# A change to a kernel

A Trainium2 kernel in raw Bass. Each change is traced through the code before it is run; then its result is given, and at the end why.

## The inputs

From the reference program:

~~~python
D_MODEL = 1024
BATCH = 1
SEQ = 512
DEPTH = 1
MIX_WIDTH = D_MODEL
HEAD_DIM = 64
NSA_HEADS = 8
NSA_KV_GROUPS = 2
HEADS_PER_GROUP = NSA_HEADS // NSA_KV_GROUPS
NSA_WIDTH = NSA_HEADS * HEAD_DIM
KV_WIDTH = NSA_KV_GROUPS * HEAD_DIM
CONV_WIDTH = MIX_WIDTH - NSA_WIDTH
CONV_GROUPS = CONV_WIDTH // HEAD_DIM
CONV_K = 3
CMP_STRIDE = 16
CMP_BLOCK = 2 * CMP_STRIDE
CMP_HIDDEN = 128
SLC_BLOCK = 64
SLC_TOPK = 8
WINDOW = 256
Q_BLOCK = 64
FORCE_BONUS = 1.0e4
N_BUCKETS = 32
MAX_DISTANCE = 128
MEM_HEADS = 4
MEM_HEAD_DIM = 64
MEM_WIDTH = MEM_HEADS * MEM_HEAD_DIM
MEM_LEN = 256
FFN_HIDDEN = -(-8 * D_MODEL // (3 * 256)) * 256
RMS_EPS = 1e-6
NEG_INF = -1e30
IN_SIZES = (NSA_WIDTH,) + (KV_WIDTH,) * 6 + (3 * NSA_HEADS,) + (CONV_WIDTH,) * 3
IN_WIDTH = sum(IN_SIZES)
IN_SPLITS = tuple(int(s) for s in np.cumsum(IN_SIZES)[:-1])
CHUNK = 64
LEFT_CHUNKS = 8
A_HEADS = 8
A_HEAD_DIM = 64
A_WIDTH = A_HEADS * A_HEAD_DIM
REL_CLIP = 128
B_HEADS = 4
B_HEAD_DIM = 128
def setup_inputs(seed=0):
    out = dict(first_inputs(seed))
    for name, value in second_inputs(seed + 1).items():
        if name != "x":
            out[name + "_2"] = value
    return out
def setup_inputs(seed=0):
    import zlib
    import numpy as np
    out = dict(_drawn_inputs(seed))
    spreads = {}
    factors = {'b_ada_2': 6.157,
     'norm1_g_2': 8.0,
     'conv_w_2': 4.907,
     'conv_b_2': 64.0,
     'b_igate_2': 64.0,
     'b_fgate_2': 5.329,
     'rel_bias_2': 8.0,
     'mlstm_norm_g_2': 22.005,
     'norm2_g_2': 8.0,
     'final_g_2': 7.875}
    for name, (base, spread) in spreads.items():
        noise = np.random.default_rng([zlib.crc32(name.encode()), seed]).standard_normal(out[name].shape)
        drawn = base * np.exp(spread * noise) if base else spread * noise
        out[name] = __import__('jax').numpy.asarray(drawn.astype(out[name].dtype))
    for name, factor in factors.items():
        out[name] = (out[name] * factor).astype(out[name].dtype)
    return out
~~~

## The kernel

This version passes the check below. Parts that the changes do not touch are left out, as marked.

~~~python
from contextlib import ExitStack
import math
import numpy as np
import concourse.bass as bass
from concourse import mybir
F32 = mybir.dt.float32
F32R = mybir.dt.float32r
U32 = mybir.dt.uint32
ALU = mybir.AluOpType
ACT = mybir.ActivationFunctionType
AX = mybir.AxisListType
P = 128
T = 512
NT = T // P
D = 1024
KD = D // P
NH, HD = 8, 64
# ... lines 18 to 161 left out
def build(nc, weights, x_in, mem_in, smalls_in, consts_in, sel_in, win_in, cmp_in, band_in, out):
    ctx = ExitStack()
    with ctx:
        def sb(name, shape, dt=F32):
            return ctx.enter_context(nc.sbuf_tensor(name, shape, dt))
        def sem(name):
            return ctx.enter_context(nc.semaphore(name))
# ... lines 169 to 178 left out
        rms = sb("rms", [P, T])
        full = sb("full", [P, T])
        rstd = sb("rstd", [P, T])
        mod = sb("mod", [P, 48])
        condT = sb("condT", [P, 8])
        gmod = sb("gmod", [P, 16])
        eps = sb("eps", [P, 2])
        tiny = sb("tiny", [P, 1])
# ... lines 187 to 209 left out
        o_tok = at(15376, NT, T)
# ... lines 211 to 219 left out
        o_mean = at(27860, 2, NT)
# ... lines 221 to 260 left out
        den = at(28160, 64)
# ... lines 262 to 297 left out
        bank = [ctx.enter_context(nc.psum_tensor(f"bank{n}", [P, T], F32)) for n in range(6)]
        wide = ctx.enter_context(nc.psum_tensor("bank6_and_7", [P, 2 * T], F32))
# ... lines 300 to 305 left out
        def sm(name, k=0, n=1, rows=P):
            a = SMALL[name][0] + k
            return small[0:rows, a:a + n]
# ... lines 309 to 325 left out
        low_ready = sem("low_ready")
# ... lines 327 to 333 stand in the diff
        evac_dve = sem("evacuated_by_dve")
        act_chain = sem("act_chain")
        dve_chain = sem("dve_chain")
# ... lines 337 to 348 left out
        o_square = sem("o_square")
# ... lines 350 to 356 stand in the diff
        o_turned = sem("o_turned")
# ... lines 358 to 370 left out
        eps_set = sem("eps_set")
        x3_ready = sem("x3_ready")
        cond_ready = sem("cond_ready")
        ada_done = sem("ada_done")
        conv2_acc = sem("conv2_acc")
        conv2_ready = sem("conv2_ready")
        ones_ready = sem("ones_ready")
        rows_ln = sem("rows_ln")
# ... lines 379 to 386 left out
        lqk_ready = sem("lqk_ready")
# ... lines 388 to 394 stand in the diff
        keys_loaded = sem("keys_loaded")
# ... lines 396 to 443 left out
        assert tiles_ == KINDS.count("S")
# ... lines 445 to 465 left out
        for idx in range(len(NORMS)):
# ... lines 467 to 474 left out
        U_WIN, U_SEL, U_MEM, U_BAND = 0, 32, 64, 80
        G_WIN, G_CMP, G_SEL, G_MEM, G_BAND, GROUPS = 0, 4, 8, 12, 16, 20
        S_BANK = (0, 1, 6, 7)
        def nsa_unit(i):
            return i // NH, (i % NH) // 2 + 4 * (i % 2)
        def win_blocks(i):
# ... lines 481 to 580 left out
        def _(pool):
            flat_biases = [b.rearrange("p a b -> p (a b)")[:, n:n + D] for b in (bias_win, bias_sel)
                           for n in range(0, NH * b.shape[2], D)]
# ... lines 584 to 588 left out
            def add_square(idx, k):
                n = norm_base[idx] + k
                pool.wait_ge(sq_ready, n + 1)
                sum_ = square_sum_in(idx)
# ... lines 593 to 599 stand in the diff
                nc.gpsimd.tensor_tensor(sum_, before, sq[:, n % 2, :], ALU.add).then_inc(sq_summed, 1)
            count = 0
            for n, kind in enumerate(KINDS):
# ... lines 603 to 612 left out
                for idx, name in POOLED.items():
                    for k in range(1, KD - 1):
                        if tile_of[first[name] + k] + 2 == count:
# ... lines 616 to 622 stand in the diff
                        nc.gpsimd.tensor_tensor(xT[:, k, :], xT[:, k, :], yF[:, k, :], ALU.add).then_inc(ff_added, 1)
            def split_low(e):
# ... lines 625 to 645 left out
        def _(act_e):
            a = nc.scalar
            def link(ins, n=[0]):
                n[0] += 1
                ins.then_inc(act_chain, 1)
                act_e.wait_ge(act_chain, n[0])
# ... lines 652 to 656 left out
            def square(idx, k, src, free=T):
# ... lines 658 to 660 left out
                a.activation(sq[:, n % 2, 0:free], src(k), ACT.Square).then_inc(sq_ready, 1)
            def root(idx, width, free=T):
# ... lines 663 to 678 stand in the diff
                    if k == 0 and name == "wd":
                        act_e.wait_ge(ada_done, 6)
# ... lines 681 to 685 left out
            def high(name, k, dst, free=T, shift=None):
                n = split_base[name] + k
                act_e.wait_ge(full_ready, full_base[name] + k + 1)
                if shift is not None:
                    a.activation(dst, whole(n)[:, 0:free], ACT.Identity, bias=shift(k)).then_inc(high_ready, 1)
                    return
                a.activation(dst, whole(n)[:, 0:free], ACT.Copy).then_inc(high_ready, 1)
            def raw_high(idx, k, gain):
                a.activation(h_split[:, 0, k, :], xT[:, k, :], ACT.Copy, scale=gain(k)).then_inc(high_ready, 1)
            def highs(name, dst, free=T, shift=None):
                for k in range(split_count[name]):
                    high(name, k, dst[:, 0, k, :], free, shift)
            split_tiles = [n for n, kind in enumerate(KINDS) if kind == "S"]
# ... lines 699 to 715 left out
            def take(j, dst, func=ACT.Copy, scale=1.0, m=P, n=T, bias=0.0):
                weight_high(j)
                act_e.wait_ge(proj_done, j + 1)
                return a.activation(dst, bank[bank_of[j]][0:m, 0:n], func, scale=scale, bias=bias).then_inc(evac_act, 1)
            def exponential(u0, i, blocks, col):
                u, w = u0 + i, P * blocks(i)
                act_e.wait_ge(logits_ready, u + 1)
                a.activation(prob[:, u % 4, 0:w], prob[:, u % 4, 0:w], ACT.Exp, scale=-1.0,
                             bias=least[:, col(i):col(i) + 1],
                             accum_out=total[:, col(i):col(i) + 1]).then_inc(prob_ready, 1)
            def softmax(u0, units, blocks, col, after=None, begun=0):
                for pair in range(units // 2 + 1):
                    for half in range(2):
                        i = 2 * pair + half
# ... lines 730 to 732 left out
                        if i >= 0:
# ... lines 734 to 737 left out
                            a.activation(probT[:, u % 2, 0:w], bank[2 + u % 2][:, 0:w],
# ... lines 739 to 744 stand in the diff
            for k in range(KD):
                act_e.wait_ge(x_loaded[k], 16)
                raw_high(0, k, lambda k: sm("norm0", k))
# ... lines 748 to 751 left out
            act_e.dma_start(bias_sel, sel_in.rearrange("p (a b) -> p a b", a=NH)).then_inc(bias_loaded, 16)
            act_e.dma_start(bias_win, win_in.rearrange("p (a b) -> p a b", a=NH)).then_inc(bias_loaded, 16)
            act_e.dma_start(bias_cmp, cmp_in.rearrange("p (a b c) -> p a b c", a=NH, b=NT)).then_inc(bias_loaded, 16)
# ... lines 755 to 770 left out
            a.activation(hid_four[:, :, :, 0:NCMP], turned_hid[:, 2:4].unsqueeze(2).to_broadcast([P, 2, 4, NCMP]),
# ... lines 772 to 782 left out
                weight_high(j + k)
# ... lines 784 to 789 stand in the diff
            weight_high(j, ahead=0)
# ... lines 791 to 793 left out
            win_col = lambda i: i // NH * NH + nsa_unit(i)[1]
            for i in range(2):
                exponential(U_WIN, i, win_blocks, win_col)
            act_e.wait_ge(rcol_ready, 1)
            for t in range(NT):
# ... lines 799 to 804 stand in the diff
                act_e.wait_ge(cmp_shifted, t + 1)
                a.activation(prob[:, t, 0:256], prob[:, t, 0:256], ACT.Exp, scale=-1.0).then_inc(cmp_prob, 1)
# ... lines 807 to 813 left out
            def square_rows(t):
                act_e.wait_ge(head_out, G_SEL + t + 1)
                wait(act_e, o_square, t)
                a.activation(sq[:, 0, :], o_tok[:, t, :], ACT.Square,
                             accum_out=o_mean[:, 0, t:t + 1]).then_inc(o_square, 1)
            def beside_selected(pair):
                if pair % 3 == 0 and pair // 3 - 1 in range(4):
                    high(1, pair // 3 - 1, conv_split[:, pair // 3 - 1, 1, :])
                if pair % 4 == 0 and pair >= 8:
# ... lines 823 to 834 stand in the diff
                a.activation(merged[:, 0, c, :], bank[(6, 7, 2, 3)[c]][:, :], ACT.Copy,
                             scale=sm("gn_nsa", c)).then_inc(o_high, 1)
# ... lines 837 to 851 left out
            def split_and_square(k):
                before_(k)
                raw_high(4, k, lambda k: sm("norm2", k))
# ... lines 855 to 862 left out
            root(4, D)
# ... lines 864 to 870 stand in the diff
                act_e.wait_ge(normed, plain_norms[5] + k + 1)
                raw_high(6, k, lambda k: sm("norm4", k))
                square(6, k, lambda k: xT[:, k, :])
            root(6, D)
            a.activation(condT[:, :], sm("cond", 0, 8), ACT.Silu).then_inc(cond_ready, 1)
            cast_upto(tile_of[first["ffn"]] + 3)
            for m in range(KF):
# ... lines 878 to 881 left out
                weight_high(j + 1)
# ... lines 883 to 895 stand in the diff
                (ff_added, BY_POOL.index(k) + 1) if k in BY_POOL else (normed, plain_norms[7] + k + 1)))
            weight_high(first["cv2"])
            highs(8, h_split, shift=lambda k: mod[:, k:k + 1])
            def conv2_silu(k):
                act_e.wait_ge(conv2_acc, k + 1)
                a.activation(cv2[:, k, :], conv_acc[:, k % 2, :], ACT.Silu,
                             bias=sm("conv_b2", k)).then_inc(conv2_ready, 1)
# ... lines 903 to 906 left out
            take(first["if"], row_i, ACT.Identity, m=BH, bias=sm("b_if", 0, 1, BH))
# ... lines 908 to 913 stand in the diff
                weight_high(j)
# ... lines 915 to 920 left out
            link(a.activation(row_a, row_a, ACT.Exp, scale=-1.0))
            a.activation(row_a, row_a, ACT.Ln, bias=eps[0:BH, 1:2]).then_inc(rows_ln, 1)
            for t in range(NT):
                take(first["va"] + t, va[:, t, :])
                if t == 0:
                    act_e.wait_ge(rows_m, 1)
                    a.activation(row_f, row_f, ACT.Exp, scale=-1.0).then_inc(rows_exp, 1)
# ... lines 928 to 933 left out
            def decay(i):
# ... lines 935 to 940 left out
                last = a.activation(wdec[:, i % 2, 0:P], wdiag[:, i % 2, :], ACT.Exp, scale=-1.0, bias=b_s)
                if w > P:
                    last = a.activation(wdec[:, i % 2, P:w], mrow[h % 2][:, (s + 1) * P:T], ACT.Exp,
                                        scale=-1.0, bias=b_s)
                last.then_inc(decay_ready, 1)
            for n in range(12):
                if n < 4:
                    take(first["og"] + n, sig_o[:, n, :])
                elif n < 11:
                    take(first["qk2"] + n - 4, qk2[:, n - 4, :], scale=QS if n < 8 else 1.0)
# ... lines 951 to 960 left out
                if n < 8:
                    decay(2 * n)
# ... lines 963 to 970 stand in the diff
                    highs("yb", yb_split)
# ... lines 972 to 978 left out
            for m in range(KD):
                j = first["branch"] + 4 * m
                for g in range(2):
# ... lines 982 to 986 left out
                    if g == 0 and m:
# ... lines 988 to 994 stand in the diff
                square(9, k, lambda k: xT[:, k, :])
            root(9, D)
            weight_high(first["pq"])
            highs(9, h_split, shift=lambda k: mod[:, 24 + k:25 + k])
# ... lines 999 to 1041 left out
            for e in range(NE):
# ... lines 1043 to 1046 left out
                if e == FIRST_SPREAD - 3:
                    act_e.wait_ge(best_ready, 1)
                    a.activation(expd, expd, ACT.Exp).then_inc(best_exp, 1)
# ... lines 1050 to 1052 left out
            for e in range(NE):
                if 0 < e < NE - 1:
                    split_high(NE + e + 1)
                if e + 1 < NE:
                    weighted_high(e + 1)
# ... lines 1058 to 1064 stand in the diff
                if c == 0:
                    act_e.wait_ge(half_done, 1)
# ... lines 1067 to 1073 left out
        def _(dve):
            v = nc.vector
            chain = [0]
            def link(ins):
                chain[0] += 1
                ins.then_inc(dve_chain, 1)
                dve.wait_ge(dve_chain, chain[0])
            v.memset(rms[:, :], 0.0).then_inc(zeroed, 1)
            v.memset(eps[:, 0:1], EPS).then_inc(dve_chain, 1)
            chain[0] += 1
            dve.wait_ge(dve_chain, 1)
            v.memset(eps[:, 1:2], 1.0).then_inc(eps_set, 1)
            dve.wait_ge(consts_in_sem, 32)
            def value(name, k, make, free=T):
                n = split_base[name] + k
                wait(dve, low_ready, n - 1)
                make(k, whole(n)[:, 0:free]).then_inc(full_ready, 1)
            def low(name, k, dst, free=T, shift=None):
                n = split_base[name] + k
                dve.wait_ge(high_ready, n + 1)
                if shift is not None:
                    v.scalar_tensor_tensor(out=dst(1), in0=whole(n)[:, 0:free], scalar=shift(k), in1=dst(0),
                                           op0=ALU.add, op1=ALU.subtract).then_inc(low_ready, 1)
                    return
                v.tensor_tensor(dst(1), whole(n)[:, 0:free], dst(0), ALU.subtract).then_inc(low_ready, 1)
            def split_all(name, make, dst, free=T, shift=None):
                for k in range(split_count[name] + 1):
                    if k < split_count[name]:
                        value(name, k, make, free)
# ... lines 1103 to 1110 stand in the diff
                                                      op0=ALU.mult, op1=ALU.mult)
                    split_all(idx, one, dst, free, shift)
                    return
                for k in range(NORMS[idx]):
                    one = v.scalar_tensor_tensor(out=src(k) if add else dst(k), in0=src(k), scalar=gain(k),
                                                 in1=rstd[:, 0:free], op0=ALU.mult, op1=ALU.mult)
                    if add:
                        link(one)
                        v.tensor_tensor(dst(k), dst(k), src(k), ALU.add).then_inc(normed, 1)
                    else:
                        one.then_inc(normed, 1)
            def raw_low(idx, k, gain):
                dve.wait_ge(high_ready, split_base[idx] + k + 1)
# ... lines 1124 to 1138 stand in the diff
                                                    op0=ALU.mult, op1=ALU.mult))
                        v.tensor_tensor(xT[:, k, :], xT[:, k, :], yT[:, k, :], ALU.add).then_inc(normed, 1)
# ... lines 1141 to 1143 left out
            def leave(group, heads, col, where, gate=None, adds=None, scaled=False):
                o = bank[4 + group % 2][:, 0:heads * HD].rearrange("p (h d) -> p h d", h=heads)
                by = rrec[:, col:col + heads]
                if not scaled:
                    link(v.reciprocal(by, total[:, col:col + heads]))
# ... lines 1149 to 1154 left out
                by = by.unsqueeze(2).to_broadcast([P, heads, HD])
# ... lines 1156 to 1161 left out
                v.tensor_tensor(where, where, part, ALU.add).then_inc(head_out, 1)
            def attend(u0, units, per, blocks, bias, col, done, after=None):
                for pair in range(units // 2 + 3):
                    for i in (2 * pair, 2 * pair + 1):
                        if i >= units:
                            continue
                        u, w = u0 + i, P * blocks(i)
                        dve.wait_ge(qk_done, u + 1)
                        if u >= 4:
                            dve.wait_ge(prob_turned, u - 3)
                        x, s = prob[:, u % 4, 0:w], bank[S_BANK[u % 4]][:, 0:w]
                        if bias is None:
                            v.tensor_scalar(x, s, 0.0, 3.0e38, ALU.add, ALU.min,
                                            accum_out=least[:, col(i):col(i) + 1]).then_inc(logits_ready, 1)
                        else:
                            v.tensor_tensor_reduce(x, s, bias(i), 1.0, 3.0e38, ALU.add, ALU.min,
                                                   least[:, col(i):col(i) + 1]).then_inc(logits_ready, 1)
                    behind = 2 * (pair - 2)
                    if behind > 0 and behind % per == 0:
                        n = behind // per - 1
                        dve.wait_ge(pv_done, u0 + (n + 1) * per)
                        done(n)
                    if after:
                        after(pair)
# ... lines 1186 to 1194 left out
            for kv in range(2):
                for half in range(2):
                    one = v.tensor_tensor(placed[:, 2 * kv + half, :].rearrange("p (n j) -> p n j", j=16),
                                          qk[:, 4 + kv, :].rearrange("p (n j) -> p n j", j=16),
                                          sm("pe", 16 * half, 16).unsqueeze(1).to_broadcast([P, 32, 16]), ALU.add)
# ... lines 1200 to 1202 left out
            for j in range(4):
# ... lines 1204 to 1209 left out
                link(v.tensor_scalar(y, cx, sm("conv_w", j), None, ALU.mult))
                for k in range(1, 3):
                    link(v.scalar_tensor_tensor(out=y[:, k:T], in0=cx[:, 0:T - k], scalar=sm("conv_w", 4 * k + j),
                                                in1=y[:, k:T], op0=ALU.mult, op1=ALU.add))
                v.tensor_tensor(cc, cb, y, ALU.mult).then_inc(conv_ready, 1)
            dve.wait_ge(bias_negated, NEGATED)
            def sel_bias(i):
                t, h = nsa_unit(i)
                return bias_sel[:, h, 384 - P * t:T]
            def win_bias(i):
                t, h = nsa_unit(i)
                return bias_win[:, h, max(256 - P * t, 0):384]
            def o_heads(t):
                return o_tok[:, t, :].rearrange("p (h d) -> p h d", h=NH)
            def window_out(t):
                if t == 0:
# ... lines 1226 to 1237 stand in the diff
                low_ = least[:, 64 + NH * t:64 + NH * t + NH]
                link(v.tensor_tensor(x, bank[S_BANK[t]][:, 0:256].rearrange("p (h n) -> p h n", h=NH),
                                     bias_cmp[:, :, t, :], ALU.add))
                link(v.tensor_reduce(low_, x, AX.X, ALU.min))
                v.tensor_tensor(x, x, low_.unsqueeze(2).to_broadcast([P, NH, 32]),
                                ALU.subtract).then_inc(cmp_shifted, 1)
            for t in range(NT):
                dve.wait_ge(cmp_prob, t + 1)
                link(v.tensor_reduce(total[:, 64 + NH * t:64 + NH * t + NH],
                                     prob[:, t, 0:256].rearrange("p (h n) -> p h n", h=NH), AX.X, ALU.add))
            link(v.reciprocal(rrec[:, 64:96], total[:, 64:96]))
            link(v.tensor_tensor(rgate[:, 64:96].rearrange("p (t h) -> p t h", t=NT),
                                 rrec[:, 64:96].rearrange("p (t h) -> p t h", t=NT), gsig[:, :, 0:24:3], ALU.mult))
            for t in range(NT):
                dve.wait_ge(cmp_valued, t + 1)
                leave(G_CMP + t, NH, 64 + NH * t, o_heads(t), adds=G_WIN + t, scaled=True)
            def selected_out(t):
                leave(G_SEL + t, NH, 32 + NH * t, o_heads(t), gate=gsig[:, t, 1:24:3], adds=G_CMP + t)
            def conv_value(k, out_):
                return v.scalar_tensor_tensor(out=out_, in0=conv[:, 3 * k, :], scalar=sm("gn_conv", k), in1=rstd[:, :],
# ... lines 1258 to 1263 stand in the diff
                    low(1, k, lambda part: conv_split[:, k, 1 + part, :])
# ... lines 1265 to 1273 stand in the diff
                v.scalar_tensor_tensor(out=merged[:, 1, c, :], in0=bank[(6, 7, 2, 3)[c]][:, :],
                                       scalar=sm("gn_nsa", c), in1=merged[:, 0, c, :],
                                       op0=ALU.mult, op1=ALU.subtract).then_inc(o_low, 1)
            norm(2, lambda k: memT[:, k, :], lambda part, k: m_split[:, part, k, :], lambda k: sm("mem_norm", k), NM)
            add_and_split(3, lambda k: sm("norm1", k), 4, lambda k: sm("norm2", k))
            for k in range(2):
                scaled(first["mq"] + k, mq[:, k, :], QS)
            attend(U_MEM, 16, MH, lambda i: 2, None, lambda i: i,
# ... lines 1282 to 1288 left out
            add_and_split(5, lambda k: sm("norm3", k), 6, lambda k: sm("norm4", k))
            sums = sq[:, :, :].rearrange("p a b -> p (a b)")
            ada_at = [n for n, kind in enumerate(KINDS) if kind == "A"]
            def ada_tile(c):
# ... lines 1293 to 1301 left out
                else:
                    dve.wait_ge(ada_used, c)
                    ins = v.scalar_tensor_tensor(out=sums, in0=w, scalar=condT[:, c % KD:c % KD + 1], in1=sums,
                                                 op0=ALU.mult, op1=ALU.add)
                ins.then_inc(ada_used, 1)
            def hidden_value(m, out_):
                j = first["ffn"] + 2 * m + 1
                dve.wait_ge(proj_done, j + 1)
                link(v.tensor_tensor(out_, bank[bank_of[j]][:, :], rstd[:, :], ALU.mult))
                dve.wait_ge(ff_silu, m + 1)
                return v.tensor_tensor(out_, out_, ff_gate[:, m % 2, :], ALU.mult)
            for m in range(KF):
# ... lines 1314 to 1319 left out
                if m:
                    low("ff", m - 1, lambda part: ff_split[:, part, m - 1, :])
            low("ff", KF - 1, lambda part: ff_split[:, part, KF - 1, :])
            dve.wait_ge(ada_done, 6)
            link(v.tensor_tensor(mod[:, :], bank[6][:, 0:48], sm("b_ada", 0, 48), ALU.add))
            link(v.scalar_tensor_tensor(out=gmod[:, 0:8], in0=mod[:, 8:16], scalar=1.0, in1=sm("norm1_2", 0, 8),
# ... lines 1326 to 1334 stand in the diff
                if i == 1:
# ... lines 1336 to 1338 left out
                link(v.scalar_tensor_tensor(out=product_, in0=yF[:, k, :], scalar=sm("norm5", k), in1=bank[6][:, :] if i else rstd[:, :],
                                            op0=ALU.mult, op1=ALU.mult))
                v.tensor_tensor(xT[:, k, :], xT[:, k, :], product_, ALU.add).then_inc(
                    normed, k - (mine[i - 1] if i else -1))
            norm(8, lambda k: xT[:, k, :], lambda part, k: h_split[:, part, k, :], lambda k: gmod[:, k:k + 1],
                 shift=lambda k: mod[:, k:k + 1])
# ... lines 1345 to 1348 left out
            for k in range(8):
# ... lines 1350 to 1354 left out
                link(v.tensor_scalar(y, u, sm("conv_w2", 24 + k), None, ALU.mult))
                for d in range(1, 4):
                    one = v.scalar_tensor_tensor(out=y[:, d:T], in0=u[:, 0:T - d],
                                                 scalar=sm("conv_w2", 8 * (3 - d) + k), in1=y[:, d:T],
                                                 op0=ALU.mult, op1=ALU.add)
# ... lines 1360 to 1365 left out
            v.tensor_scalar(row_f, row_f, sm("b_if", 1, 1, BH), None, ALU.add).then_inc(f_row, 1)
# ... lines 1367 to 1372 left out
            v.tensor_tensor(row_f, row_a, row_i, ALU.add).then_inc(rows_m, 1)
            dve.wait_ge(cols_out, 1)
            scale = P ** -0.5
            for i in range(BH * NT + 1):
                if i < BH * NT:
# ... lines 1378 to 1382 left out
                    v.tensor_tensor(wdiag[:, i % 2, :], mrow[h % 2][:, s * P:(s + 1) * P],
                                    const[:, C_TRI:C_TRI + P], ALU.add).then_inc(diag_ready, 1)
                if i >= 1:
# ... lines 1386 to 1392 left out
                    v.scalar_tensor_tensor(out=wqk[:, h % 2, WQK_AT[s]:WQK_AT[s] + w], in0=bank[n % 2][:, 0:w], scalar=scale,
                                           in1=wdec[:, n % 2, 0:w], op0=ALU.mult, op1=ALU.mult).then_inc(lqk_ready, 1)
                if i >= 1 and (i - 1) % NT == NT - 1:
                    h = (i - 1) // NT
                    dve.wait_ge(lpv_done, h + 1)
                    for t in range(NT):
                        o = bank[2 + t // 2][:, (t % 2) * 256:(t % 2) * 256 + P + 1]
                        d = den[:, 32 + t * BH + h:33 + t * BH + h]
# ... lines 1401 to 1403 left out
                        link(v.reciprocal(d, d))
                        v.tensor_scalar(hb_tok[:, t, h * P:(h + 1) * P], o[:, 0:P], d, None,
                                        ALU.mult).then_inc(lnum_out, 1)
# ... lines 1407 to 1416 stand in the diff
                dve.wait_ge(turned, 2 + c + 1)
                return v.scalar_tensor_tensor(out=out_, in0=bank[2 + c][:, :], scalar=sm("mlstm_g", c),
                                              in1=sig_o[:, c, :], op0=ALU.mult, op1=ALU.mult)
            split_all("yb", yb_value, lambda part, k: yb_split[:, part, k, :])
            attend(U_BAND, 32, NH, causal_blocks, lambda i: bias_band[:, i % NH, 384 - P * (i // NH):T], lambda i: i,
                   lambda t: leave(G_BAND + t, NH, NH * t, oa_tok[:, t, :].rearrange("p (h d) -> p h d", h=NH)))
# ... lines 1423 to 1426 left out
            for m in range(KD):
# ... lines 1428 to 1434 left out
                value("y2", m, lambda k, out_: v.tensor_tensor(out_, gate_ab[:, 2, :], gate_ab[:, 3, :], ALU.add))
# ... lines 1436 to 1438 left out
            for k in range(8):
                j = first["w_out2"] + k
                dve.wait_ge(proj_done, j + 1)
                v.scalar_tensor_tensor(out=xT[:, k, :], in0=bank[bank_of[j]][:, :], scalar=mod[:, 16 + k:17 + k],
                                       in1=xT[:, k, :], op0=ALU.mult, op1=ALU.add).then_inc(evac_dve, 1)
# ... lines 1444 to 1465 left out
            for pair in range(8):
                dve.wait_ge(score_out, 2 * pair + 2)
# ... lines 1468 to 1569 left out
            def axpy(j):
# ... lines 1571 to 1577 left out
                v.scalar_tensor_tensor(out=wide[:, :], in0=rows_, scalar=coef[:, j:j + 1], in1=wide[:, :],
                                       op0=ALU.mult, op1=ALU.add).then_inc(gather_used, 1)
# ... lines 1580 to 1614 left out
            for k in range(KD):
                dve.wait_ge(peer_turned, k + 1)
                v.scalar_tensor_tensor(out=xT[:, k, :], in0=bank[2 + k % 2][:, :], scalar=mod[:, 40 + k:41 + k],
                                       in1=xT[:, k, :], op0=ALU.mult, op1=ALU.add).then_inc(x3_ready, 1)
            dve.wait_ge(x3_ready, KD)
            norm(10, lambda k: xT[:, k, :], lambda k: hT[:, k, :], lambda k: sm("final_g", k))
        @block.tensor
        def _(pe):
# ... lines 1623 to 1638 left out
                tile[0] += n
            def square_sum(idx, k, free=T):
# ... lines 1641 to 1647 stand in the diff
                for k in range(NORMS[idx]):
                    square_sum(idx, k, free)
            def keep_busy(count, b=5):
                for n in range(count):
                    mm(bank[b][:, :], ones, const[:, 0:T], start=True, stop=True)
# ... lines 1653 to 1659 stand in the diff
            def release(n, which=None):
                held[which or w_used] += n
# ... lines 1662 to 1670 left out
            def parts_of(pair, *index):
                return [pair[(slice(None), part) + index] for part in range(2)]
# ... lines 1673 to 1699 left out
            def token_major(x, n, tiles=NT, per=2, before=None):
                width = D // per
# ... lines 1702 to 1723 left out
            def attend(u0, g0, units, per, q, k, blocks, head, vals, before_turn=None, begun=0, busy=(0, 0)):
                def scores(i):
                    if i >= begun:
                        score(u0 + i, P * blocks(i), q(i), k(i))
                def turn_prob(i):
                    u = u0 + i
                    pe.wait_ge(prob_ready, u + 1)
                    if u >= 2:
                        pe.wait_ge(probT_ready, u - 1)
                    for c in range(blocks(i)):
                        last = nc.tensor.transpose(bank[2 + u % 2][:, c * P:(c + 1) * P],
                                                   prob[:, u % 4, c * P:(c + 1) * P], ident)
                    last.then_inc(prob_turned, 1)
                def values(i):
                    u, g, h = u0 + i, g0 + i // per, head(i)
                    pe.wait_ge(probT_ready, u + 1)
                    if i % per == 0 and g >= 2:
                        pe.wait_ge(head_out, g - 1)
                    for c in range(blocks(i)):
                        last = mm(bank[4 + g % 2][:, h * HD:(h + 1) * HD], probT[:, u % 2, c * P:(c + 1) * P],
                                  vals(i, c), start=(c == 0), stop=(c == blocks(i) - 1))
                    last.then_inc(pv_done, 1)
                for pair in range(units // 2 + 2):
                    if pair < units // 2:
                        scores(2 * pair)
                        scores(2 * pair + 1)
                    if pair == 1 and before_turn:
                        before_turn()
                    for half in range(2):
                        if pair >= 2:
                            values(2 * (pair - 2) + half)
                        if 1 <= pair <= units // 2:
                            turn_prob(2 * (pair - 1) + half)
                    if pair < 2:
                        keep_busy(busy[pair], (3, 5)[pair])
# ... lines 1759 to 1764 left out
            def turn(count, src, free, base):
                for c in range(count):
                    if c >= 2:
                        pe.wait_ge(free, base + c - 1)
# ... lines 1769 to 1773 left out
            for n in range(8):
                mm(bank[5][:, :], rms[:, 0:P], rms[:, :], start=True, stop=True)
# ... lines 1776 to 1782 left out
            dense(1, h_split, ready=split_and_sum(0))
# ... lines 1784 to 1790 stand in the diff
            dense(3, h_split)
# ... lines 1792 to 1815 left out
            for g in range(2):
                mm(bank[2][:, 0:NCMP], sm("w2k", g * P, P), hid[:, 0, g, 0:NCMP], start=(g == 0), stop=(g == 1))
# ... lines 1818 to 1822 left out
            def nsa_head(i):
                return nsa_unit(i)[1]
            def nsa_q(i):
                t, h = nsa_unit(i)
                g = h // 4
                return qk[g * HD:(g + 1) * HD, h % 4, t * P:(t + 1) * P]
            def nsa_k(i, branch, lo):
                t, h = nsa_unit(i)
                g = h // 4
                return qk[g * HD:(g + 1) * HD, 6 + branch, lo * P:(t + 1) * P]
            def nsa_v(i, branch, c):
                g = nsa_unit(i)[1] // 4
                a0 = 256 * branch + g * HD
                return vtok[:, c, a0:a0 + HD]
            def first_near(i):
                return max(i // NH - 2, 0)
            def sum_conv(q):
                if q == 3:
                    pe.wait_ge(*taken(first["conv"] + 11))
                    for i in range(2):
                        score(U_WIN + i, P * win_blocks(i), nsa_q(i), nsa_k(i, 1, first_near(i)))
                if q == 2:
                    pe.wait_ge(rcol_ready, 1)
                if q >= 2:
                    square_sum(1, 2 * q - 4)
# ... lines 1848 to 1854 stand in the diff
            pe.wait_ge(logits_ready, U_SEL)
            for t in range(NT):
# ... lines 1857 to 1880 left out
            attend(U_SEL, G_SEL, 32, NH, nsa_q, lambda i: nsa_k(i, 0, 0), causal_blocks, nsa_head,
# ... lines 1882 to 2153 left out
~~~

## The check

Each version is built for the chip and then run in the instruction-level simulator with its race detector on. The run must end, and the outputs must be finite and agree with the reference within bounds. A version can fail by a data race, a semaphore race, a deadlock, NaN or inf, wrong values, a read of memory that it has not written, or a refusal by the build. The simulator fills memory that was never written with NaN and refuses most reads of bytes that still belong to an earlier tile.

## Change 1, to the kernel above

~~~diff
--- before.py
+++ after.py
@@ -327,7 +327,7 @@
         bias_negated = sem("bias_negated")
         sq_ready = sem("square_ready")
         sq_summed = sem("square_summed")
-        rms_ready = sem("rms_ready")
+        rstd_ready = sem("rstd_ready")
         normed = sem("normed")
         proj_done = sem("proj_done")
         evac_act = sem("evacuated_by_act")
@@ -350,7 +350,6 @@
         o_rms = sem("o_rms")
         o_normed = sem("o_normed")
         ff_scaled = sem("ff_output_scaled_by_act")
-        ff_inverse = sem("ff_inverse")
         ff_inverse_copied = sem("ff_inverse_copied")
         ff_multiplied = sem("ff_multiplied_by_pool")
         ff_added = sem("ff_added_by_pool")
@@ -388,7 +387,7 @@
         lpv_done = sem("lpv_done")
         lnum_out = sem("lnum_out")
         hb_sq = sem("hb_square_mean")
-        hb_rms = sem("hb_rms")
+        hb_inverse = sem("hb_inverse_rms")
         hb_ready = sem("hb_ready")
         f_row = sem("f_row_taken")
         og_sig = sem("output_gate_sigmoid")
@@ -593,7 +592,7 @@
                 if k > 1:
                     pool.wait_ge(sq_summed, n - 1)
                 elif idx != 3:
-                    pool.wait_ge(rms_ready, idx)
+                    pool.wait_ge(rstd_ready, idx)
                     pool.wait_ge(low_ready, splits_before(idx))
                     pool.wait_ge(normed, plain_norms[idx])
                 before = sq[:, (n - 1) % 2, :] if k == 1 else sum_
@@ -616,7 +615,7 @@
                             add_square(idx, k)
                 if count == tile_of[first["cv2"]]:
                     pool.wait_ge(ff_scaled, len(BY_POOL))
-                    pool.wait_ge(ff_inverse, 1)
+                    pool.wait_ge(rstd_ready, 8)
                     for i, k in enumerate(BY_POOL):
                         nc.gpsimd.tensor_tensor(yF[:, k, :], yF[:, k, :], rstd[:, :], ALU.mult).then_inc(ff_multiplied, 1)
                         pool.wait_ge(ff_multiplied, i + 1)
@@ -663,16 +662,16 @@
                 act_e.wait_ge(sq_summed, norm_base[idx + 1])
                 wait(act_e, normed, plain_norms[idx])
                 wait(act_e, low_ready, splits_before(idx))
-                a.activation(rms[:, 0:free], bank[7][:, 0:free], ACT.Sqrt, bias=eps[:, 0:1],
-                             scale=1.0 / width).then_inc(rms_ready, 1)
+                link(a.activation(rms[:, 0:free], bank[7][:, 0:free], ACT.Ln, bias=eps[:, 0:1], scale=1.0 / width))
+                a.activation(rstd[:, 0:free], rms[:, 0:free], ACT.Exp, scale=-0.5).then_inc(rstd_ready, 1)
             def norm(idx, src, width, free=T, ready=None):
                 for k in range(NORMS[idx]):
                     if ready:
                         act_e.wait_ge(*ready(k))
                     square(idx, k, src, free)
                 root(idx, width, free)
-            def root_table():
-                a.activation(tiny[:, :], eps[:, 0:1], ACT.Sqrt)
+            def log_exp_table():
+                nc.scalar.preload_act_table_set("natural_log_exp_and_others")
             def take_and_norm(idx, name, dst, between=None):
                 for k in range(KD):
                     take(first[name] + k, dst[:, k, :])
@@ -739,6 +738,7 @@
                                          ACT.Copy).then_inc(probT_ready, 1)
                     if after:
                         after(pair)
+            log_exp_table()
             weight_high(first["qk"], ahead=0)
             act_e.wait_ge(eps_set, 1)
             act_e.wait_ge(consts_in_sem, 32)
@@ -784,6 +784,7 @@
             def square_conv(k):
                 act_e.wait_ge(conv_ready, k + 1)
                 square(1, k, lambda k: conv[:, 3 * k, :])
+            log_exp_table()
             square_conv(0)
             square_conv(1)
             j = first["vtok"]
@@ -799,6 +800,7 @@
                 take(j + t, vtok[:, t, :], n=408, scale=rcol[:, t:t + 1])
             act_e.wait_ge(*taken(j + 3))
             a.activation(gsig, vtok[:, :, 384:408], ACT.Sigmoid).then_inc(gates_sig, 1)
+            log_exp_table()
             weight_high(first["w_out"])
             softmax(U_WIN, 32, win_blocks, win_col, begun=2)
             for t in range(NT):
@@ -823,12 +825,11 @@
                     square_rows(pair // 4 - 2)
             softmax(U_SEL, 32, causal_blocks, lambda i: 32 + i // NH * NH + nsa_unit(i)[1],
                     after=beside_selected)
-            a.activation(tiny[:, :], eps[:, 0:1], ACT.Sqrt)
             for t in range(3, NT):
                 square_rows(t)
             act_e.wait_ge(o_square, NT)
-            a.activation(o_mean[:, 1, :], o_mean[:, 0, :], ACT.Sqrt, bias=eps[:, 0:1],
-                         scale=1.0 / 512).then_inc(o_rms, 1)
+            link(a.activation(o_mean[:, 1, :], o_mean[:, 0, :], ACT.Ln, bias=eps[:, 0:1], scale=1.0 / 512))
+            a.activation(o_mean[:, 1, :], o_mean[:, 1, :], ACT.Exp, scale=-0.5).then_inc(o_rms, 1)
             act_e.dma_start(memT, mem_in.rearrange("k p m -> p k m")).then_inc(mem_loaded, 16)
             for c in range(4):
                 act_e.wait_ge(o_turned, c + 1)
@@ -864,7 +865,6 @@
             weight_high(first["mo"])
             softmax(U_MEM, 16, lambda i: 2, lambda i: i)
             highs("om", om_split)
-            root_table()
             take_and_norm(5, "mo", yT)
             weight_high(first["ffn"])
             for k in range(KD):
@@ -883,13 +883,13 @@
                 if m:
                     high("ff", m - 1, ff_split[:, 0, m - 1, :])
             high("ff", KF - 1, ff_split[:, 0, KF - 1, :])
-            root_table()
+            log_exp_table()
             def scale_for_pool(k):
                 if k in BY_POOL:
                     act_e.wait_ge(sq_ready, norm_base[7] + k + 1)
                     a.activation(yF[:, k, :], yF[:, k, :], ACT.Copy, scale=sm("norm5", k)).then_inc(ff_scaled, 1)
             take_and_norm(7, "wd", yF, between=scale_for_pool)
-            act_e.wait_ge(ff_inverse, 1)
+            act_e.wait_ge(rstd_ready, 8)
             a.activation(bank[6][:, :], rstd[:, :], ACT.Copy).then_inc(ff_inverse_copied, 1)
             act_e.dma_start(bias_band, band_in.rearrange("p (a b) -> p a b", a=NH)).then_inc(band_loaded, 16)
             norm(8, lambda k: xT[:, k, :], D, ready=lambda k: (
@@ -908,6 +908,7 @@
             cast_upto(tile_of[first["vb"]])
             conv2_silu(6)
             conv2_silu(7)
+            log_exp_table()
             act_e.wait_ge(ones_ready, 1)
             for t in range(NT):
                 j = first["vb"] + t
@@ -963,8 +964,8 @@
                     decay(2 * n + 1)
                 if n == 9:
                     act_e.wait_ge(hb_sq, 1)
-                    a.activation(den[:, 16:32], den[:, 0:16], ACT.Sqrt, bias=eps[:, 0:1],
-                                 scale=1.0 / P).then_inc(hb_rms, 1)
+                    link(a.activation(den[:, 16:32], den[:, 0:16], ACT.Ln, bias=eps[:, 0:1], scale=1.0 / P))
+                    a.activation(den[:, 16:32], den[:, 16:32], ACT.Exp, scale=-0.5).then_inc(hb_inverse, 1)
                 if n == 10:
                     act_e.wait_ge(*taken(first["og"] + 3))
                     a.activation(sig_o, sig_o, ACT.Sigmoid).then_inc(og_sig, 1)
@@ -988,7 +989,7 @@
                         high("y2", m - 1, y2_split[:, 0, m - 1, :])
             weight_high(first["w_out2"], ahead=0)
             high("y2", KD - 1, y2_split[:, 0, KD - 1, :])
-            root_table()
+            log_exp_table()
             for k in range(KD):
                 weight_high(first["w_out2"] + k)
                 act_e.wait_ge(*taken(first["w_out2"] + k))
@@ -1058,7 +1059,7 @@
                 if e == AXPY_FROM - 3:
                     act_e.wait_ge(gather_used, PICKS)
                     a.activation(dots, dots, ACT.Gelu_apprx_tanh).then_inc(dots_gelu, 1)
-            root_table()
+            log_exp_table()
             act_e.wait_ge(gather_used, 2 * PICKS)
             a.activation(peer_tok[:, 0, :], wide[:, :], ACT.Copy).then_inc(acc_copied, 1)
             for c in range(2):
@@ -1103,8 +1104,7 @@
                     if k:
                         low(name, k - 1, lambda part: dst(part, k - 1), free, shift)
             def norm(idx, src, dst, gain, free=T, shift=None, add=False):
-                dve.wait_ge(rms_ready, idx + 1)
-                link(v.reciprocal(rstd[:, 0:free], rms[:, 0:free]))
+                dve.wait_ge(rstd_ready, idx + 1)
                 if idx in split_base:
                     def one(k, out_):
                         return v.scalar_tensor_tensor(out=out_, in0=src(k), scalar=gain(k), in1=rstd[:, 0:free],
@@ -1124,15 +1124,13 @@
                 v.scalar_tensor_tensor(out=h_split[:, 1, k, :], in0=xT[:, k, :], scalar=gain(k), in1=h_split[:, 0, k, :],
                                        op0=ALU.mult, op1=ALU.subtract).then_inc(low_ready, 1)
             def late_rstd(idx):
-                dve.wait_ge(rms_ready, idx + 1)
-                link(v.reciprocal(rstd[:, :], rms[:, :]))
+                dve.wait_ge(rstd_ready, idx + 1)
             def scaled(j, dst, scale=1.0):
                 dve.wait_ge(proj_done, j + 1)
                 v.scalar_tensor_tensor(out=dst, in0=bank[bank_of[j]][:, :], scalar=scale, in1=rstd[:, :],
                                        op0=ALU.mult, op1=ALU.mult).then_inc(evac_dve, 1)
             def add_and_split(idx, gain, late, late_gain):
-                dve.wait_ge(rms_ready, idx + 1)
-                link(v.reciprocal(rstd[:, :], rms[:, :]))
+                dve.wait_ge(rstd_ready, idx + 1)
                 for k in range(KD + 1):
                     if k < KD:
                         link(v.scalar_tensor_tensor(out=yT[:, k, :], in0=yT[:, k, :], scalar=gain(k), in1=rstd[:, :],
@@ -1226,12 +1224,7 @@
                     dve.wait_ge(gates_sig, 1)
                     link(v.tensor_scalar(gsig[:, 0, 0:24:3], gsig[:, 0, 0:24:3], rowmask, None, ALU.mult))
                 leave(G_WIN + t, NH, NH * t, o_heads(t), gate=gsig[:, t, 2:24:3])
-            def conv_rstd(pair):
-                if pair == 0:
-                    dve.wait_ge(rms_ready, 2)
-                    link(v.reciprocal(rstd[:, :], rms[:, :]))
-            attend(U_WIN, 32, NH, win_blocks, win_bias, lambda i: i // NH * NH + nsa_unit(i)[1], window_out,
-                   after=conv_rstd)
+            attend(U_WIN, 32, NH, win_blocks, win_bias, lambda i: i // NH * NH + nsa_unit(i)[1], window_out)
             for t in range(NT):
                 dve.wait_ge(cmp_logits, t + 1)
                 x = prob[:, t, 0:256].rearrange("p (h n) -> p h n", h=NH)
@@ -1258,6 +1251,8 @@
                                               op0=ALU.mult, op1=ALU.mult)
             def split_conv(pair):
                 k, step = divmod(pair - 2, 3)
+                if pair == 2:
+                    dve.wait_ge(rstd_ready, 2)
                 if k in range(4) and step == 0:
                     value(1, k, conv_value)
                 if k in range(4) and step == 2:
@@ -1265,9 +1260,8 @@
             attend(U_SEL, 32, NH, causal_blocks, sel_bias, lambda i: 32 + i // NH * NH + nsa_unit(i)[1], selected_out,
                    after=split_conv)
             dve.wait_ge(o_rms, 1)
-            link(v.reciprocal(o_mean[:, 0, :], o_mean[:, 1, :]))
             for t in range(NT):
-                v.tensor_scalar(o_tok[:, t, :], o_tok[:, t, :], o_mean[:, 0, t:t + 1], None,
+                v.tensor_scalar(o_tok[:, t, :], o_tok[:, t, :], o_mean[:, 1, t:t + 1], None,
                                 ALU.mult).then_inc(o_normed, 1)
             for c in range(4):
                 dve.wait_ge(o_high, c + 1)
@@ -1326,9 +1320,7 @@
                                         op0=ALU.add, op1=ALU.mult))
             link(v.scalar_tensor_tensor(out=gmod[:, 8:16], in0=mod[:, 32:40], scalar=1.0, in1=sm("norm2_2", 0, 8),
                                         op0=ALU.add, op1=ALU.mult))
-            dve.wait_ge(rms_ready, 8)
-            v.reciprocal(rstd[:, :], rms[:, :]).then_inc(ff_inverse, 1)
-            dve.wait_ge(ff_inverse, 1)
+            dve.wait_ge(rstd_ready, 8)
             mine = [k for k in range(KD) if k not in BY_POOL]
             for i, k in enumerate(mine):
                 product_ = bank[3 + i % 2][:, :]
@@ -1407,10 +1399,9 @@
             dve.wait_ge(lnum_out, BH * NT)
             link(v.tensor_tensor(hsq, hb_tok, hb_tok, ALU.mult))
             v.tensor_reduce(den[:, 0:16], hsq.rearrange("p t (h d) -> p (t h) d", h=BH), AX.X, ALU.add).then_inc(hb_sq, 1)
-            dve.wait_ge(hb_rms, 1)
-            link(v.reciprocal(den[:, 0:16], den[:, 16:32]))
+            dve.wait_ge(hb_inverse, 1)
             by_head_ = hb_tok.rearrange("p t (h d) -> p (t h) d", h=BH)
-            v.tensor_tensor(by_head_, by_head_, den[:, 0:16].unsqueeze(2).to_broadcast([P, 16, P]),
+            v.tensor_tensor(by_head_, by_head_, den[:, 16:32].unsqueeze(2).to_broadcast([P, 16, P]),
                             ALU.mult).then_inc(hb_ready, 1)
             dve.wait_ge(og_sig, 1)
             def yb_value(c, out_):
@@ -1641,7 +1632,7 @@
                 n = norm_base[idx] + k
                 pe.wait_ge(sq_ready, n + 1)
                 if k == 0 and idx:
-                    pe.wait_ge(rms_ready, idx)
+                    pe.wait_ge(rstd_ready, idx)
                 mm(bank[7][:, 0:free], ones, sq[:, n % 2, 0:free], start=(k == 0),
                    stop=(k == NORMS[idx] - 1)).then_inc(sq_summed, 1)
             def norm(idx, free=T):
@@ -1653,7 +1644,7 @@
             def sum_over_partitions(idx):
                 last_square = norm_base[idx] + KD - 1
                 pe.wait_ge(sq_summed, last_square - 1)
-                pe.wait_ge(rms_ready, idx)
+                pe.wait_ge(rstd_ready, idx)
                 mm(bank[7][:, :], ones, square_sum_in(idx), start=True, stop=False)
                 pe.wait_ge(sq_ready, last_square + 1)
                 mm(bank[7][:, :], ones, sq[:, last_square % 2, :], start=False, stop=True).then_inc(sq_summed, 2)
@@ -1784,7 +1775,7 @@
             square_sum(0, KD - 1)
             dense(7, h_split)
             pe.wait_ge(*taken(first["qk"]))
-            pe.wait_ge(rms_ready, 1)
+            pe.wait_ge(rstd_ready, 1)
             for t in range(NT):
                 last = mm(bank[7][:, t:t + 1], rstd[:, t * P:(t + 1) * P], ident[:, 0:1], start=True, stop=True)
             last.then_inc(rcol_done, 1)
@@ -1848,7 +1839,7 @@
                     square_sum(1, 2 * q - 3)
             pe.wait_ge(cmp_done, 6)
             token_major(h_split, 408, before=sum_conv)
-            pe.wait_ge(rms_ready, 2)
+            pe.wait_ge(rstd_ready, 2)
             attend(U_WIN, G_WIN, 32, NH, nsa_q, lambda i: nsa_k(i, 1, first_near(i)), win_blocks, nsa_head,
                    lambda i, c: nsa_v(i, 1, first_near(i) + c),
                    before_turn=lambda: pe.wait_ge(*taken(first["vtok"] + 3)), begun=2, busy=(0, 6))
~~~

### Trace

1. The hunks in diff order:
   - Semaphores: `rms_ready` becomes `rstd_ready`, `ff_inverse` is removed, `hb_rms` becomes `hb_inverse`.
   - Pool: `add_square` waits on `rstd_ready`; the `yF` multiply waits on `rstd_ready` 8.
   - ACT `root`: Ln from bank 7 into `rms`, then Exp into `rstd`.
   - ACT tables: preloads replace the Sqrt warm-ups.
   - ACT `o_mean[:, 1, :]` and `den[:, 16:32]`: Ln, then Exp in place.
   - ACT wd part: the `bank[6]` copy waits on `rstd_ready` 8.
   - DVE `norm`, `late_rstd`, `add_and_split`: the reciprocals go.
   - DVE conv: `conv_rstd` goes, and a wait enters `split_conv`.
   - DVE output rows: read `o_mean[:, 1]` and `den[:, 16:32]`.
   - DVE at norm 7: the reciprocal and `ff_inverse` go.
   - PE: waits renamed for square sums, for `rcol` and before the `U_WIN` `attend`.

2. Arithmetic and legality. `exp(-0.5*ln(s/width + eps))` is 1/sqrt of the old argument. EPS keeps it above zero, so Ln is finite. Bias is the [P,1] `eps[:, 0:1]`, as before. The operands are PSUM to SBUF, then SBUF to SBUF, with fp32 outputs. The Trainium skill's ScalarE page puts both exp and ln in `natural_log_exp_and_others`, which is the preloaded set. `root` with free 256 writes and reads `[:, 0:256]` on both engines for norm 2. This matches.

3. Is Ln finished before Exp reads? `link` does `ins.then_inc(act_chain, 1)` and `act_e.wait_ge(act_chain, n[0])`, with a list default that keeps counting over calls. Calls 1, 2 and later wait for 1, 2 and later. The in-place pairs on `o_mean` and `den` use the same link, and DVE waits on `o_rms` 1 or `hb_inverse` 1, both raised by the Exp. These close.

4. `rstd` now has ACT as its writer, so each earlier reader must be finished before the next `root`.
   - Root 0: first writer; PE reads `rstd` for `rcol` after `pe.wait_ge(rstd_ready, 1)`, DVE after `rstd_ready` 1.
   - Root 1: is PE's `rcol` read finished? PE waits `rcol_ready` 1 at q == 2 before `square_sum(1, ...)`, which root 1 awaits through `sq_summed`. The read is finished. DVE's earlier `scaled` reads precede the conv products in its queue, and all four `conv_ready` counts feed the squares that root 1 awaits through `sq_summed`.
   - Root 2: `wait(act_e, low_ready, splits_before(idx))` comes after the conv splits by its name; each conv low follows `full_ready`, which follows the read of `rstd`.
   - Root 3: the same wait covers the norm 2 splits.

5. Middle and last roots.
   - Root 4 and root 6: their squares follow the `normed` increments of `add_and_split`, and the product that reads `rstd` is linked before that increment.
   - Root 5: norm 4's readers scale `mq`, which PE needs for the logits whose outcome feeds "mo".
   - Root 7: `hidden_value` reads `rstd` before `full_ready`; the ff splits feed PE's wd product, which the takes await.
   - Root 8: the squares wait for `ff_added` or `normed` at each k, so Pool's `rstd` read and DVE's first product are past. ACT's own copy is past too: DVE's later products wait for it (`ff_inverse_copied`), and their `normed` increments come before the squares.
   - Roots 9 and 10: the shifted split of the previous norm is counted in `low_ready`.
   No overwrite of `rstd` is found in the printed lines.

6. Conv split. `split_conv` waits `rstd_ready` 2 at pair 2, and k = divmod(0, 3) = (0, 0) is the first `value(1, 0, ...)`. The last value, k = 3, falls at pair 11, behind the same wait. Reads follow the write.

7. What went with the removed norm 7 block? The old DVE lines were `dve.wait_ge(rms_ready, 8)`, `v.reciprocal(rstd...).then_inc(ff_inverse, 1)`. They stood after
   `link(v.tensor_tensor(mod[:, :], bank[6][:, 0:48], sm("b_ada", 0, 48), ALU.add))`.
   That add is linked, so `ff_inverse` 1 also told any waiter that DVE had finished with bank 6. ACT waited for it before `a.activation(bank[6][:, :], rstd[:, :], ACT.Copy)`, which overwrites all 512 columns, including 0:48.

8. Does `rstd_ready` 8 carry that fact? It is raised by ACT's own Exp in root 7, so the copy's new wait says only that ACT completed its own instruction. Root 7's waits are `sq_summed` up to `norm_base[8]`, `normed` at `plain_norms[7]`, and `low_ready` at the splits before 7. The last ff low, `low("ff", KF - 1, ...)`, precedes the `mod` add in DVE's queue. The normed counts are from earlier norms. None implies the add.

9. Could `act_e.wait_ge(ada_done, 6)` in `take_and_norm` for wd close it? DVE itself waits for the same `ada_done` 6 before the add, so that signal precedes the read. It orders PE's bank 6 writes before ACT, but not DVE's read before ACT.

10. Other paths from DVE to ACT after the add: two linked `gmod` operations use `dve_chain`, which the printed code waits for only on DVE. Then DVE itself waits `rstd_ready` 8, and its next outside signals are the `normed` increments. Those come after the first product, and later products wait for the copy. Pool's `yF` multiply waits for `ff_scaled` and `rstd_ready` 8, neither from DVE. PE's wd products need the ff lows, which precede the add. Lines 679 to 685 and 1336 to 1338 are not printed; no printed line supplies an edge.

11. Consequence: DVE reads `bank[6][:, 0:48]` and ACT writes `bank[6][:, :]` with no order between them. ACT usually arrives later, after eight wd takes, so values may still be right, but time alone is no order. The Trainium skill's PSUM page says two engines on one bank and quadrant need a semaphore between them, and lists ScalarE write with VectorE read among the collisions.

12. Weighing: tables, arithmetic, in-place pairs and the `rstd` overwrites close. The lost edge of `ff_inverse` on bank 6 stays open on every schedule as a missing order, with no wrong count that could hang. The forecast is a data race on bank 6, reported by the detector.

Verdict before the run: it fails with a data race (chance of passing: 17 in 100).

### Result

The version failed with a data race.

~~~text
PsumBankConflict: PSUM bank conflict (core 0): Activation WRITE(bank6_and_7) and the earlier DVE READ(bank6_and_7) both use PSUM bank 6, partitions 0-31, and nothing orders them: the earlier instruction is DVE instruction #489 and engine Activation is only synchronized with DVE instructions through #488.
Prior Instruction I-8516 : DVE TensorTensor wait:S[ada_done]>=6 out=[dt.float32@mod_set:[[48, 128], [1, 48]]] in=[dt.float32@bank6_and_7_set:[[1024, 128], [1, 48]], dt.float32@small_set+76:[[554, 128], [1, 48]]] op=AluOpType.add  update:S[dve_chain]++1
Current Instruction I-4848 : ACT Activation wait:S[rstd_ready]>=8 out=[dt.float32@bank6_and_7_set:[[1024, 128], [1, 512]]] in=[dt.float32@rstd_set:[[512, 128], [1, 512]], 0, 1, 0] func=ActivationFunctionType.Copy  update:S[ff_inverse_copied]++1
~~~

## Trying a fix

Steps 7 to 10 found this fault. DVE #489, the `mod` add reading `bank[6][:, 0:48]`, is what removed `ff_inverse` ordered before the copy that overwrites 512 columns; the copy's `rstd_ready` 8 stops at #488. ACT needs a DVE signal raised after that add; Pool never touches bank 6.

~~~diff
--- before.py
+++ after.py
@@ -351,4 +351,5 @@
         o_normed = sem("o_normed")
         ff_scaled = sem("ff_output_scaled_by_act")
+        mod_taken = sem("mod_taken")
         ff_inverse_copied = sem("ff_inverse_copied")
         ff_multiplied = sem("ff_multiplied_by_pool")
@@ -891,4 +892,5 @@
             take_and_norm(7, "wd", yF, between=scale_for_pool)
             act_e.wait_ge(rstd_ready, 8)
+            act_e.wait_ge(mod_taken, 1)
             a.activation(bank[6][:, :], rstd[:, :], ACT.Copy).then_inc(ff_inverse_copied, 1)
             act_e.dma_start(bias_band, band_in.rearrange("p (a b) -> p a b", a=NH)).then_inc(band_loaded, 16)
@@ -1319,6 +1321,7 @@
             link(v.scalar_tensor_tensor(out=gmod[:, 0:8], in0=mod[:, 8:16], scalar=1.0, in1=sm("norm1_2", 0, 8),
                                         op0=ALU.add, op1=ALU.mult))
-            link(v.scalar_tensor_tensor(out=gmod[:, 8:16], in0=mod[:, 32:40], scalar=1.0, in1=sm("norm2_2", 0, 8),
-                                        op0=ALU.add, op1=ALU.mult))
+            v.scalar_tensor_tensor(out=gmod[:, 8:16], in0=mod[:, 32:40], scalar=1.0, in1=sm("norm2_2", 0, 8),
+                                   op0=ALU.add, op1=ALU.mult).then_inc(mod_taken, 1)
+            dve.wait_ge(mod_taken, 1)
             dve.wait_ge(rstd_ready, 8)
             mine = [k for k in range(KD) if k not in BY_POOL]
~~~

`mod_taken` rises after the second `gmod` product, which is issued only once the linked `mod` add has completed, so the copy follows the read of bank 6. DVE raises it before its own wait for `rstd_ready` 8, so no cycle forms, and it replaces the removed semaphore in number. `rstd_ready` 8 still orders ACT's Exp before its copy. The remaining risk is a later race, perhaps in left-out lines, that this first error hid. Chance of passing: 86 in 100.

The patched version passed the check.

The run confirms that the `mod_taken` edge orders the read before the copy and the check reported no second fault behind it; the patched version was not run on a chip. It is a cure, and the whole Ln and Exp scheme stays. The signal comes two `gmod` products later than the read needs; `ff_inverse` also stood behind both.

## Why change 1 failed

The Trainium skill's PSUM page gives the rule: two engines' accesses to one bank and quadrant need a semaphore between them. Before the change, the reciprocal's increment stood after the linked add and supplied it.

On a chip (not run) the order is equally absent; the PSUM page lists a ScalarE write against a VectorE read as a collision, and an early Copy would spoil `mod`. Whether timing would let them meet is not shown.

The trace in hindsight. Steps 7 to 10 decided it. The message settles the doubt over the unprinted lines: no edge came from them.

One detail is false, in step 10: it says that lines 679 to 685 are not printed, but lines 679 and 680 are printed (line 680 is the `act_e.wait_ge(ada_done, 6)` that step 9 quotes), and only 681 to 685 are left out there. The conclusion of step 10 does not depend on it. Step 1 is also inexact: three preloads replace Sqrt warm-ups, two warm-ups go without a replacement, and four preloads stand at new places; its list also groups some hunks out of diff order. The fault does not depend on this.

Steps 4 and 5 lean partly on left-out bodies; the patched version keeps the same `rstd` scheme and the check raised nothing there.

To carry over. When a computation moves to another engine and its semaphore wait is replaced, list everything the old increment implied by its place in the old engine's queue, including reads of a PSUM bank that the waiter then overwrites.
